# A change to a kernel

A Trainium2 kernel in raw Bass. Each change is traced through the code before it is run; then its result is given, and at the end why.

## The inputs

From the reference program:

~~~python
D_MODEL = 1024
BATCH = 1
SEQ = 1024
DEPTH = 1
D_POOL = D_MODEL
POOL_WINDOWS = (2, 4, 8, 16)
POOL_GROUPS = len(POOL_WINDOWS)
POOL_GROUP_WIDTH = D_POOL // POOL_GROUPS
D_SSM = D_MODEL
SSM_GROUP = 16
SSM_GROUPS = D_SSM // SSM_GROUP
SSM_STATE = 64
DT_MIN = 1e-3
DT_MAX = 1e-1
RMS_EPS = 1e-6
IN_SPLITS = (D_POOL, 2 * D_POOL, 2 * D_POOL + D_SSM, 2 * D_POOL + 2 * D_SSM,
             2 * D_POOL + 2 * D_SSM + D_MODEL)
IN_COLS = 2 * D_POOL + 2 * D_SSM + 2 * D_MODEL
kernel_name = 'hybrid_pool_s5_gated_block'
_drawn_inputs = setup_inputs
def setup_inputs(seed: int = 0) -> dict:
    key = jax.random.key(seed)
    ks = jax.random.split(key, 24)
    f32 = jnp.float32
    def nrm(k, shape, s):
        return jax.random.normal(k, shape, f32) * s
    G, P, H = SSM_GROUPS, SSM_STATE, SSM_GROUP
    n_idx = jnp.arange(P, dtype=f32)
    return {
        'x': nrm(ks[0], (BATCH, SEQ, D_MODEL), 1.0),
        'c': nrm(ks[1], (BATCH, D_MODEL), 1.0),
        'w_ada': nrm(ks[2], (DEPTH, D_MODEL, 3 * D_MODEL), 0.5 * D_MODEL ** -0.5),
        'b_ada': nrm(ks[3], (DEPTH, 3 * D_MODEL), 0.02),
        'norm_pre': 1.0 + nrm(ks[4], (DEPTH, D_MODEL), 0.02),
        'norm_post': 1.0 + nrm(ks[5], (DEPTH, D_MODEL), 0.02),
        'w_in': nrm(ks[6], (DEPTH, D_MODEL, IN_COLS), D_MODEL ** -0.5),
        'pool_w': nrm(ks[7], (DEPTH, POOL_GROUPS, POOL_GROUP_WIDTH, POOL_GROUP_WIDTH),
                      POOL_GROUP_WIDTH ** -0.5),
        'pool_scale': 1.0 + nrm(ks[8], (DEPTH, D_POOL), 0.02),
        'ssm_a_re': -0.5 + nrm(ks[9], (DEPTH, G, P), 0.01),
        'ssm_a_im': math.pi * n_idx + nrm(ks[10], (DEPTH, G, P), 0.01),
        'ssm_log_dt': jax.random.uniform(ks[11], (DEPTH, G), f32,
                                         math.log(DT_MIN), math.log(DT_MAX)),
        'ssm_b_re': nrm(ks[12], (DEPTH, G, P, H), (2 * H) ** -0.5),
        'ssm_b_im': nrm(ks[13], (DEPTH, G, P, H), (2 * H) ** -0.5),
        'ssm_c_re': nrm(ks[14], (DEPTH, G, H, P), P ** -0.5),
        'ssm_c_im': nrm(ks[15], (DEPTH, G, H, P), P ** -0.5),
        'ssm_d': nrm(ks[16], (DEPTH, G, H), 0.5),
        'glu_w': nrm(ks[17], (DEPTH, D_SSM, D_SSM), D_SSM ** -0.5),
        'glu_b': nrm(ks[18], (DEPTH, D_SSM), 0.02),
        'w_branch_pool': nrm(ks[19], (DEPTH, D_POOL, D_MODEL), D_POOL ** -0.5),
        'w_branch_ssm': nrm(ks[20], (DEPTH, D_SSM, D_MODEL), D_SSM ** -0.5),
        'w_out': nrm(ks[21], (DEPTH, D_MODEL, D_MODEL), D_MODEL ** -0.5),
    }
def setup_inputs(seed=0):
    import zlib
    import numpy as np
    out = dict(_drawn_inputs(seed))
    spreads = {}
    factors = {'norm_pre': 6.655,
     'norm_post': 22.46,
     'pool_scale': 25.821,
     'ssm_a_re': 64.0,
     'ssm_a_im': 43.256,
     'ssm_log_dt': 50.68,
     'ssm_b_re': 61.04,
     'ssm_b_im': 61.2,
     'ssm_c_re': 59.496,
     'ssm_c_im': 61.12,
     'glu_w': 6.216,
     'glu_b': 64.0}
    for name, (base, spread) in spreads.items():
        noise = np.random.default_rng([zlib.crc32(name.encode()), seed]).standard_normal(out[name].shape)
        drawn = base * np.exp(spread * noise) if base else spread * noise
        out[name] = __import__('jax').numpy.asarray(drawn.astype(out[name].dtype))
    for name, factor in factors.items():
        out[name] = (out[name] * factor).astype(out[name].dtype)
    return out
~~~

## The kernel

This version passes the check below. Parts that the changes do not touch are left out, as marked.

~~~python
from contextlib import ExitStack
import concourse.bass as bass
from concourse import mybir
from concourse.alu_op_type import AluOpType as ALU
ACT = mybir.ActivationFunctionType
F32 = mybir.dt.float32
F32R = mybir.dt.float32r
I32 = mybir.dt.int32
P = 128
D = 1024
KT = D // P
SEQ = 1024
CH = 8
NC = SEQ // CH
HALF = 512
G = 64
SG = 16
NS = 64
GB = P // SG
# ... lines 20 to 27 left out
for a in range(0, KT, 2):
    HOST += [("up", a), ("zp", a), ("us", a + 1), ("up", a + 1), ("zp", a + 1), ("us", a + 2) if a < 6 else ("gs", 4)]
HOST += [("gs", 5)]
for a in range(0, KT, 2):
    HOST += [("gp", a), ("bp", a), ("gp", a + 1), ("ga", a), ("ga", a + 1), ("bp", a + 1)]
for a in range(KT):
    HOST += [("zs", a), ("gl", a)]
HOST += [("gs", 6), ("gs", 7)] + [("bs", n) for n in range(KT)]
FIRST = [("gs", n) for n in range(KT)] + [("zs", 0)]
PAIRS = [("us", a) for a in range(0, KT, 2)] + [("gp", a) for a in range(0, KT, 2)] + [("zs", a) for a in (1, 3, 5)]
NP = len(PAIRS)
USES, JOBS = list(FIRST), list(FIRST)
for m in range(KT):
    USES += [("up", m), ("zp", m)]
    JOBS += [("up", m)] + ([("pp", m - 2), ("pp", m - 1)] if m in (2, 4, 6) else []) + [("zp", m)]
# ... lines 43 to 56 stand in the diff
S_ORDER = [(j, i) for j in range(NP) for i in (P1, P2, P6, P5, P7, P4, P3)]
S_POS = {u: n for n, u in enumerate(S_ORDER)}
RING, BANKS = 8, 5
ADDS = {P6: 1, P2: 2, P7: 3, P4: 5, P5: 6, P3: 7}
# ... lines 61 to 69 left out
def previous(p):
    if p == 4:
        return JOB[USES[0]]
# ... lines 73 to 87 left out
        self.eng, self.sem, self.k = eng, sem, 0
# ... lines 89 to 96 left out
def build(nc, x, c_d, cols_d, consts_d, a_re_d, a_im_d, log_dt_d, bc_d, w_ada_d, wstream_d, pool_d, w_out_d, out):
    ctx = ExitStack()
    with ctx:
        def sem(name):
            return ctx.enter_context(nc.semaphore(name))
        def psum(name):
            return ctx.enter_context(nc.psum_tensor(name, [P, 2 * HALF], F32))
        cur = [-(-nc.sbuf_base // 64) * 64]
        def at(name, shape, offset, dt=F32):
            return nc.alloc_sbuf_tensor_at(name, shape, dt, offset=offset)
# ... lines 107 to 128 left out
        gt = [new(f"gt{s}", [P, SEQ]) for s in range(2)]
# ... lines 130 to 135 left out
        cur[0] = a_at + 24 * TILE
        def hb(q, k):
            return bop[:, 2 * (k // 4):2 * (k // 4) + 2, q, k % 4, :]
        def halves(ap):
            return ap.rearrange("p (f m) -> p f m", f=2)
# ... lines 141 to 155 left out
        y_raw = at("y_raw", big, b_at)
# ... lines 157 to 198 left out
        y_act = ssm("y_act", [P, GB, NC])
# ... lines 200 to 220 left out
        r8 = new("r8", [P, KT, GB])
        stat = new("stat", [P, 6, 8])
        ones = at("ones", [P, P], cur[0])
# ... lines 224 to 229 stand in the diff
        npre, b_ada = cols[:, 0:8], cols[:, 8:32]
        npost, pscale, glu_b = cols[:, 32:40], cols[:, 40:48], cols[:, 48:56]
        ident = consts[:, 0:128]
# ... lines 233 to 242 stand in the diff
        coef_d = scratch("coef_d", [KT, P, GB * CF])
        b12_d = scratch("b12_d", [4, P, HALF])
        win_d = scratch("win_d", [KT, P, SEQ])
        wout_d = scratch("wout_d", [KT, P, SEQ])
        cos_d = scratch("cos_d", [KT // 2, P, SEQ])
        sin_d = scratch("sin_d", [KT // 2, P, SEQ])
        k_d = scratch("k_d", [KT, SG, GB, CH, SG])
        u_d = scratch("u_d", [KT, P, SEQ])
        y_d = scratch("y_d", [KT, P, SEQ])
        yp_d = scratch("yp_d", [KT, P, SEQ])
        m1_d = scratch("m1_d", [KT, P, SEQ])
        gs_d = scratch("gs_d", [KT, P, SEQ])
        gp_d = scratch("gp_d", [KT, P, SEQ])
        zs_d = scratch("zs_d", [KT, P, SEQ])
        pair_d = {"us": u_d, "gp": gp_d, "zs": zs_d}
        def two(name):
            return [sem(name + "0"), sem(name + "1")]
        small_in = sem("small_in")
        ada_in = [sem(f"ada_in{q}") for q in range(KT)]
# ... lines 262 to 268 stand in the diff
        x_sums, x_var, x_root, x_scaled = sem("x_sums"), sem("x_var"), sem("x_root"), sem("x_scaled")
        h_ready, h_done = sem("h_ready"), sem("h_done")
        b12_stored, b12_in, b12_hi, b12_lo = (sem("b12_stored"), sem("b12_in"), sem("b12_hi"),
# ... lines 272 to 277 left out
        pair_in = two("pair_in")
        pair_sum, pair_hi, pair_lo = sem("pair_sum"), sem("pair_hi"), sem("pair_lo")
        st_done, copied, added, func_done = sem("st_done"), sem("copied"), sem("added"), sem("func_done")
        pair_stored = two("pair_stored")
# ... lines 282 to 287 left out
        win_in, wout_in, taps_in, tables_in, u_loaded = (sem("win_in"), sem("wout_in"), sem("taps_in"),
                                                         two("tables_in"), two("u_loaded"))
# ... lines 290 to 292 left out
        y_done, y_taken, y_stored = sem("y_done"), sem("y_taken"), sem("y_stored")
        pw_in, pw_hi_done, pw_ready = sem("pw_in"), sem("pw_hi_done"), sem("pw_ready")
        pooled, pool_hi_done, pool_lo_done = sem("pooled"), sem("pool_hi_done"), sem("pool_lo_done")
        yp_stored = two("yp_stored")
        gs_stored = two("gs_stored")
        zs_stored = sem("zs_stored")
        y_loaded = sem("y_loaded")
        m1_stored = two("m1_stored")
        in_hi_done, in_lo_done = sem("in_hi_done"), sem("in_lo_done")
# ... lines 302 to 308 stand in the diff
        o_sums, o_var, o_root, o_ready = sem("o_sums"), sem("o_var"), sem("o_root"), sem("o_ready")
        out_stored = two("out_stored")
        block = ctx.enter_context(nc.Block())
# ... lines 312 to 320 stand in the diff
            tt, stt, ts = nc.vector.tensor_tensor, nc.vector.scalar_tensor_tensor, nc.vector.tensor_scalar
            var, root, r, t = stat[:, 1, cols_], stat[:, 2, cols_], stat[:, 3, cols_], stat[:, 4, cols_]
            steps.do(nc.vector.reciprocal(r, root))
            steps.do(tt(t, r, r, ALU.mult))
            steps.do(stt(t, t, -0.5, var, ALU.mult, ALU.mult))
            steps.do(stt(t, t, 1.5, r, ALU.add, ALU.mult))
# ... lines 327 to 378 left out
        def exp(steps, out_, in_, width):
            do = steps.do
            tt, stt, ts = nc.vector.tensor_tensor, nc.vector.scalar_tensor_tensor, nc.vector.tensor_scalar
# ... lines 382 to 406 left out
        def reduced_angles(steps):
            do, stt = steps.do, nc.vector.scalar_tensor_tensor
# ... lines 409 to 417 left out
        def sine(steps):
            do = steps.do
            tt, stt, ts = nc.vector.tensor_tensor, nc.vector.scalar_tensor_tensor, nc.vector.tensor_scalar
# ... lines 421 to 427 left out
        def cos_sin(steps):
            do = steps.do
            tt, stt, ts = nc.vector.tensor_tensor, nc.vector.scalar_tensor_tensor, nc.vector.tensor_scalar
# ... lines 431 to 516 left out
        def _(sp):
            def load_w(p):
                if p >= 2:
                    sp.wait_ge(raw_free[p % 2], p // 2)
                sp.dma_start(raw[p % 2][:, :, :], wstream_d[HOST.index(USES[p])]).then_inc(raw_in[p % 2], 16)
# ... lines 522 to 524 left out
            def load_pair(j):
# ... lines 526 to 532 left out
                kind, a = PAIRS[j]
# ... lines 534 to 569 left out
            def load_cfp(e):
                for q in range(2):
                    half_p = slice(NS * q, NS * q + NS)
                    sp.dma_start((cfp if e == 0 else cfp_a)[half_p, :, :], coef_d[2 * e + q][half_p, :].rearrange("p (g f) -> p g f", f=CF)[:, :, IO:CF]).then_inc(cfp_in, 16)
            def made(chunk):
                kind, b = chunk
# ... lines 576 to 586 left out
                else:
# ... lines 588 to 590 left out
                    for j in range(CH):
                        sp.dma_start(k_d[b][:, :, j, :], ks[SG * j:SG * j + SG, :, :]).then_inc(k_stored, 16)
                    if b + 1 < KT:
                        load_cf(b + 1)
            def store_pair(j):
                kind, a = PAIRS[j]
# ... lines 597 to 600 left out
                sp.dma_start(pair_d[kind][a], gt[j % 2][:, :]).then_inc(pair_stored[j % 2], 16)
                sp.dma_start(pair_d[kind][a + 1], rt[j % 2][:, :]).then_inc(pair_stored[j % 2], 16)
# ... lines 603 to 609 left out
            sp.wait_ge(job_out[slot(("zs", 0))], evicted(("zs", 0)))
            sp.dma_start(zs_d[0], gt[0][:, :]).then_inc(zs_stored, 16)
            for j in range(NP):
# ... lines 613 to 618 left out
                if j == NP - 1:
# ... lines 620 to 627 left out
                    for p in (len(FIRST), len(FIRST) + 1):
                        sp.dma_start(raw[p % 2][:, :, :], wstream_d[HOST.index(USES[p])]).then_inc(raw_in[p % 2], 16)
# ... lines 630 to 635 left out
            def load_u(b):
                src = u_d[b].rearrange("(g h) (t c) -> t h g c", h=SG, t=CH)
                for t in range(CH):
                    sp.dma_start(u_in[b % 2][SG * t:SG * t + SG, :, :], src[t]).then_inc(u_loaded[b % 2], 16)
            def load_wout(b):
                sp.dma_start(wout[:, :, :, :].rearrange("p g t h -> p (g t h)"), wout_d[b]).then_inc(wout_in, 16)
            def load_taps(b):
                for t in range(CH):
                    sp.dma_start(taps[SG * t:SG * t + SG, :, 0:CH - t, :], k_d[b][:, :, t:CH, :]).then_inc(taps_in, 16)
            def load_tables(b):
                src = slice(NS * (b % 2), NS * (b % 2) + NS)
                for dst, table in ((cos_t[b % 2], cos_d[b // 2]), (sin_t[b % 2], sin_d[b // 2])):
                    for r in range(2):
# ... lines 649 to 659 stand in the diff
            load_wout(0)
            pair_read(NP - 1)
            for s in range(2):
# ... lines 663 to 679 stand in the diff
                if not last:
                    load_win(m + 1)
                if m:
# ... lines 683 to 685 left out
                    if not last:
                        load_u(m + 1)
# ... lines 688 to 697 stand in the diff
                if m + 2 < KT:
                    sp.wait_ge(cos_stored, 16 * (m // 2 + 2))
# ... lines 700 to 705 stand in the diff
                sp.dma_start(yp_in[n], yp_d[n]).then_inc(tile_in[n], 16)
            for n in range(FROM_TILE):
                if n == 3:
                    sp.wait_ge(y_done, KT - 1)
                    sp.wait_ge(sq_ready, KT - 1)
                load_yp(n)
# ... lines 712 to 723 stand in the diff
            sp.wait_ge(job_out[slot(("pp", 7))], evicted(("pp", 7)))
            load_gp(0)
            load_w(p + 3)
            sp.wait_ge(y_stored, 16 * CH * KT)
            sp.wait_ge(in_lo_done, KT)
            sp.wait_ge(zs_stored, 32)
# ... lines 730 to 743 stand in the diff
                if n + 1 < KT:
                    load_gp(n + 1)
# ... lines 746 to 752 stand in the diff
                sp.wait_ge(gated, KT - 1 + n)
                sp.dma_start(gt[n][:, :], gs_d[n]).then_inc(g_in[n], 16)
            for n in range(KT):
                sp.wait_ge(in_lo_done, 2 * KT + n + 1)
                sp.dma_start(wo_raw[:, n, :], w_out_d[n * P:n * P + P, :]).then_inc(tile_in[n], 16)
            for n in range(KT):
                if n + 3 < KT:
                    load_w(USE["bs", n + 3])
                sp.wait_ge(m_lo_done, n + 1)
                if n + 2 < KT:
                    sp.dma_start(rt[n % 2][:, :], m1_d[n + 2]).then_inc(reload_in[n % 2], 16)
                    sp.dma_start(gt[n % 2][:, :], gs_d[n + 2]).then_inc(g_in[n % 2], 16)
# ... lines 765 to 779 left out
        def _(act):
            fn = nc.scalar.activation
            def split_hi(p):
                act.wait_ge(raw_in[p % 2], 16 * (p // 2) + 16)
                if previous(p) is not None:
                    act.wait_ge(mm_done, previous(p) + 1)
                fn((wx_hi if p == 2 else w_hi[p % 2])[:, :, :], raw[p % 2][:, :, :], ACT.Copy).then_inc(hi_done, 1)
            act.wait_ge(c_in, 16)
            fn(silu_row[:, :], silu_row[:, :], ACT.Silu).then_inc(silu_ready, 1)
            act.wait_ge(small_in, 16 * 5)
            fn(glub[:, :], glu_b, ACT.Copy, scale=0.5)
            for half_ in range(2):
                for t in range(4 * half_, 4 * half_ + 4):
# ... lines 793 to 795 left out
                    fn(gt[t % 2][:, :], x_tok[:, t, :], ACT.Square, accum_out=stat[:, 0, t:t + 1]).then_inc(x_sums, 1)
                act.wait_ge(x_var, half_ + 1)
                cols4 = slice(4 * half_, 4 * half_ + 4)
                fn(stat[:, 2, cols4], stat[:, 1, cols4], ACT.Sqrt).then_inc(x_root, 1)
            split_hi(0)
            split_hi(1)
            for k in range(KT):
# ... lines 803 to 807 left out
                fn(hb(0, k), halves(h_full[k][:, :]), ACT.Copy).then_inc(h_hi_done, 1)
            split_hi(2)
            act.wait_ge(h_done, KT)
            def evac(u, dst, func, **kw):
                act.wait_ge(mm_done, JOB[u] + 1)
# ... lines 813 to 815 left out
                fn(dst, src, func, **kw).then_inc(job_out[slot(u)], 1)
            def t_high(k):
                act.wait_ge(b12_stored, 16 * 4)
                act.wait_ge(t_made, 4 * k + 4)
                fn(t_hi[:, k, :, :], t_f[:, k, :, :], ACT.Copy).then_inc(t_hi_done, 1)
# ... lines 821 to 835 left out
            def pair_high(j, i):
# ... lines 837 to 842 left out
                if o >= RING:
                    act.wait_ge(st_done, S_POS[divmod(o - RING, 7)] + 1)
                elif o >= 4:
                    act.wait_ge(mm_done, JOB[FIRST[-1 if o < 6 else -2]] + 1)
# ... lines 847 to 850 left out
                fn(r_hi[o % RING // 4][:, o % 4, :].rearrange("p (k m) -> p k m", m=P), src, ACT.Copy).then_inc(pair_hi, 1)
            def copy_p1(j):
# ... lines 853 to 857 left out
                act.wait_ge(st_done, S_POS[j, P1] + 1)
                fn(gt[j % 2][:, 0:HALF], banks[S_POS[j, P1] % BANKS], ACT.Copy).then_inc(copied, 1)
            def prep_out(chunk):
# ... lines 861 to 866 left out
                fn(win_new[:, :, :].rearrange("p g q -> p (g q)"), psa[:, :], ACT.Copy).then_inc(win_ready, 1)
                act.wait_ge(a_done, b + 1)
                act.wait_ge(k_stored, 16 * CH * b)
                fn(ks[:, :, :].rearrange("p g h -> p (g h)"), psb[:, 0:P], ACT.Copy).then_inc(k_taken, 1)
# ... lines 871 to 879 left out
            for j in range(NP):
                kind, a = PAIRS[j]
# ... lines 882 to 894 left out
                else:
                    act.wait_ge(b12_in, 16 * 4)
                    fn(bop[:, 1, 0, :, :], b12[:, :, :], ACT.Copy).then_inc(b12_hi, 1)
                    act.wait_ge(st_done, S_POS[j, P7] + 1)
# ... lines 899 to 901 left out
                if kind != "us":
                    func, scale = (ACT.Tanh, 0.5) if kind == "gp" else (ACT.Silu, 1.0)
                    act.wait_ge(added, 7 * j + 6)
                    fn(rt[j % 2][:, :], rt[j % 2][:, :], func, scale=scale).then_inc(func_done, 1)
                    act.wait_ge(added, 7 * j + 7)
                    fn(gt[j % 2][:, :], gt[j % 2][:, :], func, scale=scale).then_inc(func_done, 1)
            def swap_x(m):
# ... lines 909 to 911 left out
                fn(sw2[0:NS, :], psa[NS:P, :], ACT.Copy)
                fn(sw2[NS:P, :], psa[0:NS, :], ACT.Copy, scale=-1.0).then_inc(swapped, 1)
            def swap_z(m):
                act.wait_ge(z_ready, m + 1)
                fn(sw[0:NS, :, :], st[NS:P, :, :], ACT.Copy)
                fn(sw[NS:P, :, :], st[0:NS, :, :], ACT.Copy, scale=-1.0).then_inc(swapped, 1)
            def y_out(m):
# ... lines 919 to 924 stand in the diff
                if i and m % 2 == 0:
                    act.wait_ge(mm_done, JOB["pp", m - 1] + 1)
                fn(pool_hi[:, m % 2, :].rearrange("p (t c) -> p t c", c=NC), by_residue(pb if i % 2 == 0 else pa),
                   ACT.Copy).then_inc(pool_hi_done, 1)
            act.wait_ge(st_done, len(S_ORDER))
# ... lines 930 to 932 left out
            for m in range(KT):
                i, p = m // 2, USE["up", m]
                if m:
                    act.wait_ge(pooled, m)
# ... lines 937 to 951 stand in the diff
                split_hi(p + 3)
            act.wait_ge(pooled, KT)
            evac(("zs", 7), pu[:, PAD:], ACT.Silu)
            def in_high(n):
# ... lines 956 to 958 left out
                else:
                    act.wait_ge(job_out[slot(("pp", n))], evicted(("pp", n)))
                    src = rt[n % 2][:, :]
                fn(hb(0, n), halves(src), ACT.Copy).then_inc(in_hi_done, 1)
            for n in range(FROM_TILE):
                in_high(n)
            split_hi(USE["bp", 1])
# ... lines 966 to 973 stand in the diff
            act.wait_ge(y_loaded, 16 * KT)
            for n in range(KT):
# ... lines 976 to 993 stand in the diff
            def wo_high(n):
                act.wait_ge(tile_in[n], 16 * 3 if n < FROM_TILE else 16 * 2)
                fn(wo_hi[n], wo_raw[:, n, :], ACT.Copy).then_inc(in_hi_done, 1)
            for n in range(KT - 1):
# ... lines 998 to 1003 stand in the diff
            act.wait_ge(mm_done, JOB["bs", 7] + 1)
            wo_high(3)
# ... lines 1006 to 1009 left out
            for t in range(CH):
                if t:
                    act.wait_ge(o_sums, t)
                if t < CH - 1:
                    act.wait_ge(mm_done, JOB["out", t] + 1)
                    fn(squares[:, :], ps[slot(("out", t))][:, :], ACT.Square, accum_out=stat[:, 0, t:t + 1]).then_inc(o_sums, 1)
                else:
                    for f in range(2):
                        act.wait_ge(mm_done, JOB["out", t] + 1 + f)
# ... lines 1019 to 1021 left out
                fn(stat[:, 2, t:t + 1], stat[:, 1, t:t + 1], ACT.Sqrt).then_inc(o_root, 1)
        @block.vector
        def _(dve):
            tt, stt = nc.vector.tensor_tensor, nc.vector.scalar_tensor_tensor
# ... lines 1026 to 1028 left out
            def split_lo(p):
                dve.wait_ge(hi_done, SPLIT[USES[p]] + 1)
                hi, lo = (wx_hi, wx_lo) if p == 2 else (w_hi[p % 2], w_lo[p % 2])
                tt(lo[:, :, :], raw[p % 2][:, :, :], hi[:, :, :].bitcast(F32), ALU.subtract).then_inc(raw_free[p % 2], 1)
# ... lines 1033 to 1037 left out
            for half_ in range(2):
                cols4 = slice(4 * half_, 4 * half_ + 4)
                dve.wait_ge(x_sums, 4 * half_ + 4)
                ts(stat[:, 1, cols4], stat[:, 0, cols4], 1.0 / D, EPS, ALU.mult, ALU.add).then_inc(x_var, 1)
# ... lines 1042 to 1049 left out
            dve.wait_ge(silu_ready, 1)
            do(ts(g_col[:, :], b_ada[:, KT:2 * KT], 1.0, None, ALU.add))
            def scale_shift(k):
                dve.wait_ge(ada_in[k], 32)
                rows = ada[:, 2 * (k // 4):2 * (k // 4) + 2, :, k % 4, :]
                row_sum(halves(mod_out[:, 0, :]), rows[:, :, 1, :], mod_acc[:, KT + k:KT + k + 1]).then_inc(mod_acc_done, 1)
                row_sum(halves(mod_out[:, 1, :]), rows[:, :, 0, :], mod_acc[:, k:k + 1]).then_inc(mod_acc_done, 1)
# ... lines 1057 to 1060 left out
            def split_h(k):
                dve.wait_ge(h_hi_done, k + 1)
                tt(hb(1, k), halves(h_full[k][:, :]), hb(0, k).bitcast(F32), ALU.subtract).then_inc(h_done, 1)
# ... lines 1064 to 1285 left out
            def rotate_out(m):
# ... lines 1287 to 1292 left out
                tt(sq[:, :, 1:NC], st[:, :, 0:NC - 1], sw[:, :, 0:NC - 1], ALU.subtract).then_inc(sq_ready, 1)
            def pooled_in(m):
                return pb if m // 2 % 2 == 0 else pa
            def pooling(m):
                i = m // 2
                dve.wait_ge(job_out[slot(("up", m))], evicted(("up", m)))
# ... lines 1299 to 1308 left out
                tt(first(o), pfix[:, :, :], first(pu), ALU.subtract).then_inc(pooled, 1)
            def pool_low(m):
                dve.wait_ge(pool_hi_done, m + 1)
                tt(pool_lo[:, m % 2, :].rearrange("p (t c) -> p t c", c=NC), by_residue(pooled_in(m)),
                   pool_hi[:, m % 2, :].bitcast(F32).rearrange("p (t c) -> p t c", c=NC),
                   ALU.subtract).then_inc(pool_lo_done, 1)
            def yp_out(n):
                dve.wait_ge(mm_done, JOB["pp", n] + 1)
                if n >= 2:
                    dve.wait_ge(yp_stored[n % 2], 16 * (n // 2))
                stt(rt[n % 2][:, :], ps[slot(("pp", n))][:, :], pscale[:, n:n + 1], gt[n % 2][:, :],
                    ALU.mult, ALU.mult).then_inc(job_out[slot(("pp", n))], 1)
            def pool_weights_low(i):
                dve.wait_ge(pw_hi_done, i + 1)
                tt(pw_lo[:, :, :], pw_raw[:, :, :], pw_hi[:, :, :].bitcast(F32), ALU.subtract).then_inc(pw_ready, 1)
# ... lines 1324 to 1342 left out
            def in_low(n):
                dve.wait_ge(in_hi_done, n + 1)
                src = yp_in[n] if n < FROM_TILE else rt[n % 2][:, :]
                tt(hb(1, n), halves(src), hb(0, n).bitcast(F32), ALU.subtract).then_inc(in_lo_done, 1)
# ... lines 1347 to 1351 left out
            def m1_out(n):
                dve.wait_ge(gp_in, 16 * n + 16)
                dve.wait_ge(mm_done, JOB["bp", n] + 1)
                if n >= 2:
                    dve.wait_ge(m1_stored[n % 2], 16 * (n // 2))
                stt(rt[n % 2][:, :], gt[0][:, :], 1.0, ps[slot(("bp", n))][:, :], ALU.add, ALU.mult).then_inc(job_out[slot(("bp", n))], 1)
            def gate_sum(n):
                p = USE["ga", n]
                dve.wait_ge(raw_in[p % 2], 16 * (p // 2) + 16)
                if n:
                    dve.wait_ge(gate_taken, n)
                stt(psa[:, :], raw[p % 2][:, :, :].rearrange("p k m -> p (k m)"), 1.0, silu_row[:, :], ALU.mult, ALU.mult,
                    accum_out=mod_acc[:, n % 2:n % 2 + 1]).then_inc(raw_free[p % 2], 1)
                dve.wait_ge(raw_free[p % 2], p // 2 + 1)
                stt(gate_col[:, n:n + 1], mod_acc[:, n % 2:n % 2 + 1], b_ada[:, n + 16:n + 17],
                    npost[:, n:n + 1], ALU.add, ALU.mult).then_inc(gate_taken, 1)
            def y_low(n):
# ... lines 1369 to 1404 stand in the diff
            def merge(n):
                q, last = n % 2, n == KT - 1
                if last:
# ... lines 1408 to 1410 left out
                dve.wait_ge(mm_done, JOB["bs", n] + 1)
                stt(gt[q][:, :], gt[q][:, :], 1.0, ps[slot(("bs", n))][:, :], ALU.add, ALU.mult).then_inc(job_out[slot(("bs", n))], 1)
                dve.wait_ge(job_out[slot(("bs", n))], evicted(("bs", n)))
                dve.wait_ge(reload_in[q], 16 * (n // 2) + 16)
                tt(rt[q][:, :], gt[q][:, :], rt[q][:, :], ALU.add).then_inc(m_sum, 1)
                if last:
# ... lines 1417 to 1419 left out
                tt(m_lo[:, n, :], rt[q][:, :], m_hi[:, n, :].bitcast(F32), ALU.subtract).then_inc(m_lo_done, 1)
# ... lines 1421 to 1426 left out
            dve.wait_ge(row_ready, 1)
            for t in range(CH):
                one = slice(t, t + 1)
                last = t == CH - 1
                bank = ps[slot(("out", t))]
                dve.wait_ge(o_sums, t + 1 + last)
                if last:
                    do(tt(stat[:, 0, one], stat[:, 0, one], stat[:, 5, one], ALU.add))
                ts(stat[:, 1, one], stat[:, 0, one], 0.25 / D, EPS, ALU.mult, ALU.add).then_inc(o_var, 1)
# ... lines 1436 to 1440 left out
                for n, part in enumerate(parts):
                    stt(gt[t % 2][:, part], bank[:, part], stat[:, 4, one], gate_row[:, part],
                        ALU.mult, ALU.mult).then_inc(job_out[slot(("out", t))], 1)
                    dve.wait_ge(job_out[slot(("out", t))], evicted(("out", t)) + n)
                    dve.wait_ge(reload_in[t % 2], 16 * (5 + t // 2))
                    tt(gt[t % 2][:, part], gt[t % 2][:, part], rt[t % 2][:, part], ALU.add).then_inc(o_ready, 1)
        @block.tensor
        def _(pe):
            mm = nc.tensor.matmul
            h = tuple(lambda k, f, q=q: bop[:, 2 * (k // 4) + f, q, k % 4, :] for q in range(2))
            def plain(hi, lo):
                return tuple(lambda k, f, x=x: x[:, k, f * HALF:f * HALF + HALF] for x in (hi, lo))
            def k_step(u, k, x_hi, x_lo):
                p = USE[u]
                hi, lo = (wx_hi, wx_lo) if p == 2 else (w_hi[p % 2], w_lo[p % 2])
                for q, (a, b) in enumerate(((hi, x_hi), (hi, x_lo), (lo, x_hi))):
                    for f in range(2):
                        last = mm(ps[slot(u)][:, f * HALF:f * HALF + HALF], a[:, k, :], b(k, f),
                                  start=k == 0 and q == 0, stop=k == KT - 1 and q == 2)
# ... lines 1460 to 1467 stand in the diff
                    if split is not None:
                        pe.wait_ge(in_lo_done, split + k + 1)
                    last = k_step(u, k, *xs)
                last.then_inc(mm_done, 1)
            def x_transposed(k):
                if k >= 2:
                    pe.wait_ge(h_ready, k - 1)
                for t in range(CH):
                    last = mm(xt[k % 2][:, t * P:t * P + P], x_tok[:, t, k * P:k * P + P], diag[:, t, :],
                              start=True, stop=True)
                last.then_inc(xt_done, 1)
# ... lines 1479 to 1483 left out
            for k in range(KT):
# ... lines 1485 to 1487 left out
                for n in range(2):
                    last = k_step(("gs", n), k, *h)
                    if k == KT - 1:
                        last.then_inc(mm_done, 1)
            for u in FIRST[2:]:
                product(u, h)
            def part_a(chunk):
# ... lines 1495 to 1499 left out
                for g in range(GB):
                    vg = v[:, g, :, :].rearrange("p j h -> p (j h)")
                    last = nc.tensor.transpose(psa[:, g * P:g * P + P], vg, ident)
                last.then_inc(turned, 1)
                pe.wait_ge(k_taken, b)
                for g in range(GB):
                    vg = v[:, g, :, :].rearrange("p j h -> p (j h)")
                    last = mm(psb[:, g * SG:g * SG + SG], vg, cc[:, g, :], start=True, stop=True)
                last.then_inc(a_done, 1)
# ... lines 1509 to 1513 left out
            def half_product(j, i):
                o = 7 * j + i
                pe.wait_ge(pair_lo, o + 1)
# ... lines 1517 to 1526 stand in the diff
                    if wide_b is None:
                        n = {P5: 0, P6: 1, P7: 2, P4: 3}[i]
                        b_hi, b_lo = t_hi[:, k, n, :], t_lo[:, k, n, :]
                    else:
                        b_hi, b_lo = (bop[:, wide_b, q, k, :] for q in range(2))
                    w = slice(k * P, k * P + P)
                    a_hi, a_lo = r_hi[o % RING // 4][:, o % 4, w], r_lo[o % RING // 4][:, o % 4, w]
                    for q, (a, b) in enumerate(((a_hi, b_hi), (a_hi, b_lo), (a_lo, b_hi))):
                        last = mm(bank, a, b, start=k == 0 and q == 0, stop=k == 3 and q == 2)
                last.then_inc(st_done, 1)
# ... lines 1537 to 1548 stand in the diff
                pe.wait_ge(win_in, 16 * m + 16)
                pe.wait_ge(u_loaded[m % 2], 16 * CH * (m // 2) + 16 * CH)
                pe.wait_ge(x_taken, m)
                for g in range(GB):
                    last = mm(psa[:, g * P:g * P + P], win[:, g, :], u_in[m % 2][:, g, :], start=True, stop=True)
                last.then_inc(x_done, 1)
            def part_c(m):
# ... lines 1556 to 1558 left out
                pe.wait_ge(y_taken, m)
                if m == 0:
                    pe.wait_ge(added, 7 * NP)
                for g in range(GB):
                    mm(psb[:, g * P:g * P + P], taps[:, g, :, :].rearrange("p r h -> p (r h)"), u_in[m % 2][:, g, :],
                       start=True, stop=False)
                    last = mm(psb[:, g * P:g * P + P], wout[:, g, :, :].rearrange("p r h -> p (r h)"), sq[:, g, :],
                              start=False, stop=True)
                last.then_inc(y_done, 1)
# ... lines 1568 to 1574 stand in the diff
                            last = mm(ps[slot(u)][:, f * HALF:f * HALF + HALF], a[:, 2 * q + k, :],
                                      b[:, k, f * HALF:f * HALF + HALF],
                                      start=k == 0 and p == 0, stop=k == 1 and p == 2)
                last.then_inc(mm_done, 1)
            def pool_pair_ready(i):
                pe.wait_ge(pw_ready, i + 1)
                pe.wait_ge(pool_lo_done, 2 * i + 2)
# ... lines 1582 to 1588 stand in the diff
                product(("up", m), h)
                if even and m:
# ... lines 1591 to 1594 left out
                    pool_product(m - 1)
                if m:
# ... lines 1597 to 1603 stand in the diff
            pool_pair_ready(3)
            pool_product(6)
            part_c(7)
            pool_product(7)
            for n in range(KT):
                product(("bp", n), h, 0 if n == 0 else None)
# ... lines 1610 to 1630 stand in the diff
                            pe.wait_ge(m_lo_done, k + 1)
                            pe.wait_ge(in_lo_done, 3 * KT + k + 1)
# ... lines 1633 to 1704 left out
~~~

## The check

Each version is built for the chip and then run in the instruction-level simulator with its race detector on. The run must end, and the outputs must be finite and agree with the reference within bounds. A version can fail by a data race, a semaphore race, a deadlock, NaN or inf, wrong values, a read of memory that it has not written, or a refusal by the build. The simulator fills memory that was never written with NaN and refuses most reads of bytes that still belong to an earlier tile. The race detector takes semaphore waits and drains, with what follows from them, as order. Queue order serves between TensorE's matmuls and transposes, except in the row-tile case below; on another engine it does not order a compute instruction's write after an earlier compute instruction's read, whatever the distance. It also counts as data races, when nothing orders them, two engines on one PSUM bank and 32-partition quadrant, reads included; two matmuls from different row tiles of one tiling mode into one bank and quadrant; and two Pool instructions in which different Q7 cores both read or both write the same 16 partitions, the cores being counted from each operand's start partition. A wait on an engine's compute instruction covers its earlier compute instructions. Most reads of SBUF or PSUM bytes last written under another tensor's name are refused, padding included.

## Change 1, to the kernel above

~~~diff
--- before.py
+++ after.py
@@ -43,14 +43,16 @@
 USES += [("zs", 7)]
 JOBS += [("zs", 7), ("pp", 6), ("pp", 7)]
 for a in range(0, KT, 2):
-    USES += [("bp", a), ("bp", a + 1), ("ga", a), ("ga", a + 1)]
     JOBS += [("bp", a), ("bp", a + 1)]
-for kind in ("gl", "bs"):
-    USES += [(kind, n) for n in range(KT)]
-    JOBS += [(kind, n) for n in range(KT)]
+USES += [("bp", n) for n in range(KT)]
+for a in range(0, KT, 2):
+    USES += [("gl", a), ("gl", a + 1), ("ga", a), ("ga", a + 1)]
+USES += [("bs", n) for n in range(KT)]
+JOBS += [("gl", n) for n in range(KT)] + [("bs", n) for n in range(KT)]
 JOBS += [("out", t) for t in range(KT)]
 USE = {u: p for p, u in enumerate(USES)}
 JOB = {u: j for j, u in enumerate(JOBS)}
+SLOT = [j if j < 3 else (j - 1) % 2 for j in range(len(JOBS))]
 SPLIT = {u: s for s, u in enumerate([u for u in USES if u[0] != "ga"])}
 FROM_TILE = 6
 P1, P2, P6, P5, P3, P4, P7 = range(7)
@@ -224,6 +226,7 @@
         pw_raw = new("pw_raw", [P, 4, P])
         gate_row = at("gate_row", [P, D], cur[0])
         silu_row = at("silu_row", [P, D], cur[0])
+        zs_t = [gt[1], at("zs_t", [P, SEQ], cur[0])]
         pw_hi = new("pw_hi", [P, 4, P], F32R)
         pw_lo = new("pw_lo", [P, 4, P], F32R)
         assert cur[0] <= nc.sbuf_usable_end, cur[0]
@@ -233,10 +236,10 @@
         sign = consts[:, 128:129]
         inv_n = consts[:, 149:213].rearrange("p (g t c) -> p g t c", t=CH, c=2)
         dmask = consts[:, 213:229]
-        ps = [psum("ps0"), psum("ps1")]
         psa = psum("psa")
+        ps = [psum("ps0"), psum("ps1"), psa]
         psb = psum("psb")
-        banks = [ps[1][:, 0:HALF], ps[1][:, HALF:D], ps[0][:, 0:HALF], ps[0][:, HALF:D], psb[:, HALF:D]]
+        banks = [psb[:, HALF:D], ps[1][:, 0:HALF], ps[0][:, 0:HALF], ps[0][:, HALF:D], ps[1][:, HALF:D]]
         xt = [psa, psb]
         def scratch(name, shape):
             return nc.dram_tensor(name, shape, F32).ap()
@@ -262,7 +265,7 @@
         tile_in = [sem(f"tile_in{n}") for n in range(KT)]
         raw_in, raw_free = two("raw_in"), two("raw_free")
         hi_done, mm_done = sem("hi_done"), sem("mm_done")
-        job_out = two("job_out")
+        job_out = two("job_out") + [sem("job_out2")]
         c_in, silu_ready, mod_ready = sem("c_in"), sem("silu_ready"), sem("mod_ready")
         mod_acc_done = sem("mod_acc_done")
         xt_done, h_hi_done = sem("xt_done"), sem("h_hi_done")
@@ -302,7 +305,7 @@
         gate_taken, diag_ready, row_done, row_ready = (sem("gate_taken"), sem("diag_ready"),
                                                        sem("row_done"), sem("row_ready"))
         reload_in = two("reload_in")
-        gp_in, zs_in = sem("gp_in"), sem("zs_in")
+        gp_in, zs_in = sem("gp_in"), two("zs_in")
         gated, yz_done = sem("gated"), sem("yz_done")
         g_in = two("g_in")
         m_sum, m_hi_done, m_lo_done = sem("m_sum"), sem("m_hi_done"), sem("m_lo_done")
@@ -312,9 +315,9 @@
         def by_residue(z):
             return z[:, PAD:].rearrange("p (c t) -> p t c", t=CH)
         def slot(u):
-            return JOB[u] % 2
+            return SLOT[JOB[u]]
         def evicted(u):
-            return JOB[u] // 2 + 1
+            return SLOT[:JOB[u] + 1].count(slot(u))
         x_view = x.rearrange("o (c t) d -> (o t) c d", t=CH)
         o_view = out.rearrange("o (c t) d -> (o t) c d", t=CH)
         def newton(steps, cols_, factor):
@@ -649,11 +652,6 @@
                         sp.dma_start(dst[NS * r:NS * r + NS, :, :].rearrange("p g c -> p (g c)"), table[src]).then_inc(tables_in[b % 2], 16)
             def load_pw(i):
                 sp.dma_start(pw_raw[:, :, :], pool_d[i]).then_inc(pw_in, 16)
-            def store_y(b):
-                sp.wait_ge(y_taken, b + 1)
-                dst = y_d[b].rearrange("(g h) (t c) -> t h g c", h=SG, t=CH)
-                for r in range(CH):
-                    sp.dma_start(dst[CH - 1 - r], y_act[SG * r:SG * r + SG, :, :]).then_inc(y_stored, 16)
             def store_yp(n):
                 sp.wait_ge(job_out[slot(("pp", n))], evicted(("pp", n)))
                 sp.dma_start(yp_d[n], rt[n % 2][:, :]).then_inc(yp_stored[n % 2], 16)
@@ -663,17 +661,17 @@
                 sp.wait_ge(pair_stored[s], 32 * 2)
             load_win(0)
             load_u(0)
+            load_w(USE["up", 1])
+            load_w(USE["zp", 1])
+            sp.wait_ge(st_done, len(S_ORDER))
+            load_tables(0)
             store_pair(NP - 1)
+            load_cfp(1)
+            load_pw(0)
             sp.wait_ge(taps_zero, 1)
             load_taps(0)
-            sp.wait_ge(st_done, len(S_ORDER))
-            load_tables(0)
-            load_cfp(1)
-            load_pw(0)
             load_u(1)
             load_tables(1)
-            load_w(USE["up", 1])
-            load_w(USE["zp", 1])
             for m in range(KT):
                 i, p, last = m // 2, USE["up", m], m == KT - 1
                 sp.wait_ge(x_done, m + 1)
@@ -688,10 +686,6 @@
                 if m >= 2 and m % 2 == 0:
                     store_yp(m - 2)
                     store_yp(m - 1)
-                    sp.wait_ge(pw_ready, i)
-                    load_pw(i)
-                if m:
-                    store_y(m - 1)
                 load_w(p + 4)
                 for chunk in TABLE_AT.get(m, ()):
                     made(chunk)
@@ -700,6 +694,9 @@
                     sp.wait_ge(sin_stored, 16 * (m // 2 + 2))
                     sp.wait_ge(sq_ready, m + 1)
                     load_tables(m + 2)
+                if m % 2 and not last:
+                    sp.wait_ge(pw_ready, i + 1)
+                    load_pw(i + 1)
                 load_w(p + 5)
             def load_yp(n):
                 sp.wait_ge(yp_stored[n % 2], 16 * (n // 2) + 16)
@@ -712,32 +709,28 @@
             sp.wait_ge(job_out[slot(("zs", 7))], evicted(("zs", 7)))
             sp.dma_start(zs_d[7], pu[:, PAD:]).then_inc(zs_stored, 16)
             sp.wait_ge(mm_done, JOB["pp", 7] + 1)
-            sp.dma_start(silu_row[:, :], c_d).then_inc(c_in, 16)
-            store_y(KT - 1)
             def load_gp(n):
                 sp.dma_start(gt[0][:, :], gp_d[n]).then_inc(gp_in, 16)
             def load_zs(n):
-                sp.dma_start(gt[1][:, :], zs_d[n]).then_inc(zs_in, 16)
+                sp.dma_start(zs_t[n % 2][:, :], zs_d[n]).then_inc(zs_in[n % 2], 16)
             p = USE["bp", 0]
             for s in range(2):
                 sp.wait_ge(pair_stored[s], 32 * ((NP + 1 - s) // 2))
             sp.wait_ge(job_out[slot(("pp", 7))], evicted(("pp", 7)))
             load_gp(0)
-            load_w(p + 3)
             sp.wait_ge(y_stored, 16 * CH * KT)
             sp.wait_ge(in_lo_done, KT)
             sp.wait_ge(zs_stored, 32)
             for n in range(KT):
                 sp.dma_start(y_raw[:, n, :], y_d[n]).then_inc(y_loaded, 16)
             load_zs(0)
+            load_zs(1)
             for n in range(KT):
-                if n:
-                    load_w(p + 2 * n + 3)
-                load_w(p + 2 * n + 4)
+                load_w(p + n + 4)
                 if n >= 4:
-                    for k in (2 * n - 7, 2 * n - 6):
+                    for k in (2 * n - 6, 2 * n - 5):
                         if k < KT:
-                            sp.wait_ge(yz_done, k)
+                            sp.wait_ge(yz_done, k - 1)
                             load_zs(k)
                 sp.wait_ge(job_out[slot(("bp", n))], evicted(("bp", n)))
                 sp.dma_start(m1_d[n], rt[n % 2][:, :]).then_inc(m1_stored[n % 2], 16)
@@ -746,7 +739,9 @@
             for n in range(2):
                 sp.wait_ge(m1_stored[n], 16 * 4)
                 sp.dma_start(rt[n][:, :], m1_d[n]).then_inc(reload_in[n], 16)
-            for p in range(USE["gl", 3], USE["bs", 3]):
+            sp.wait_ge(yz_done, KT)
+            sp.dma_start(silu_row[:, :], c_d).then_inc(c_in, 16)
+            for p in range(USE["bp", 0] + KT + 4, USE["bs", 3]):
                 load_w(p)
             for n in range(2):
                 sp.wait_ge(gs_stored[n], 16 * 4)
@@ -919,6 +914,11 @@
                 act.wait_ge(y_done, m + 1)
                 act.wait_ge(y_stored, 16 * CH * m)
                 fn(y_act[:, :, :].rearrange("p g c -> p (g c)"), psb[:, :], ACT.Gelu_apprx_tanh).then_inc(y_taken, 1)
+            def store_y(m):
+                act.wait_ge(y_taken, m + 1)
+                dst = y_d[m].rearrange("(g h) (t c) -> t h g c", h=SG, t=CH)
+                for r in range(CH):
+                    act.dma_start(dst[CH - 1 - r], y_act[SG * r:SG * r + SG, :, :]).then_inc(y_stored, 16)
             def pool_high(m):
                 i = m // 2
                 act.wait_ge(pooled, m + 1)
@@ -937,15 +937,17 @@
                 evac(("up", m), by_residue(pu), ACT.Copy)
                 split_hi(p + 2)
                 swap_x(m)
+                if m:
+                    y_out(m - 1)
+                pool_high(m)
+                swap_z(m)
                 if m % 2 == 0:
                     act.wait_ge(pw_in, 16 * i + 16)
                     if i:
                         act.wait_ge(mm_done, JOB["pp", m - 1] + 1)
                     fn(pw_hi[:, :, :], pw_raw[:, :, :], ACT.Copy).then_inc(pw_hi_done, 1)
                 if m:
-                    y_out(m - 1)
-                pool_high(m)
-                swap_z(m)
+                    store_y(m - 1)
                 if m >= 2:
                     act.wait_ge(job_out[slot(("pp", m - 2))], evicted(("pp", m - 2)))
                 evac(("zp", m), gt[m % 2][:, :], ACT.Silu)
@@ -966,8 +968,7 @@
             y_out(KT - 1)
             for n in range(FROM_TILE, KT):
                 in_high(n)
-            act.wait_ge(c_in, 32)
-            fn(silu_row[:, :], silu_row[:, :], ACT.Silu).then_inc(silu_ready, 1)
+            store_y(KT - 1)
             following = [("bp", n) for n in range(2, KT)] + [("gl", 0), ("gl", 1)]
             split_hi(USE[following[0]])
             split_hi(USE[following[1]])
@@ -976,18 +977,17 @@
                 fn(y_hi[:, n, :], y_raw[:, n, :], ACT.Copy).then_inc(in_hi_done, 1)
             for u in following[2:]:
                 split_hi(USE[u])
+            act.wait_ge(c_in, 32)
+            fn(silu_row[:, :], silu_row[:, :], ACT.Silu).then_inc(silu_ready, 1)
             for n in range(KT):
                 act.wait_ge(yz_done, KT)
                 act.wait_ge(job_out[slot(("bp", 7))], evicted(("bp", 7)))
                 if n >= 2:
                     act.wait_ge(gated, n - 1)
                 evac(("gl", n), gt[n % 2][:, :], ACT.Tanh, scale=0.5, bias=glub[:, n:n + 1])
-                split_hi(USE["gl", n] + 2)
+                split_hi(USE[("gl", n + 2) if n + 2 < KT else ("bs", n + 2 - KT)])
                 act.wait_ge(gated, n + 1)
                 fn(hb(0, n), halves(y_raw[:, n, :]), ACT.Copy).then_inc(in_hi_done, 1)
-                if n == 4:
-                    act.wait_ge(row_done, 1)
-                    fn(gate_row[:, :], psa[:, :], ACT.Copy).then_inc(row_ready, 1)
             def m_high(n):
                 act.wait_ge(m_sum, n + 1)
                 fn(m_hi[:, n, :], rt[n % 2][:, :], ACT.Copy).then_inc(m_hi_done, 1)
@@ -998,6 +998,9 @@
                 if n < KT - 2:
                     split_hi(USE["bs", n] + 2)
                 m_high(n)
+                if n == 4:
+                    act.wait_ge(row_done, 1)
+                    fn(gate_row[:, :], psa[:, :], ACT.Copy).then_inc(row_ready, 1)
             act.wait_ge(raw_free[1], len(USES) // 2)
             for n in range(3):
                 wo_high(n)
@@ -1369,36 +1372,34 @@
                 dve.wait_ge(in_hi_done, KT + n + 1)
                 tt(y_lo[:, n, :], y_raw[:, n, :], y_hi[:, n, :].bitcast(F32), ALU.subtract).then_inc(in_lo_done, 1)
             def yz(n):
-                dve.wait_ge(zs_in, 16 * n + 16)
+                dve.wait_ge(zs_in[n % 2], 16 * (n // 2) + 16)
                 dve.wait_ge(in_lo_done, KT + n + 1)
-                stt(y_raw[:, n, :], gt[1][:, :], 0.5, y_raw[:, n, :], ALU.mult, ALU.mult).then_inc(yz_done, 1)
-            split_lo(USE["bp", 1])
-            dve.wait_ge(silu_ready, 2)
+                stt(y_raw[:, n, :], zs_t[n % 2][:, :], 0.5, y_raw[:, n, :], ALU.mult, ALU.mult).then_inc(yz_done, 1)
             for n in range(KT):
-                if n >= 4:
-                    yz(2 * n - 8)
-                if n:
-                    split_lo(USE[("bp", n + 1) if n + 1 < KT else ("gl", 0)])
-                gate_sum(n)
+                split_lo(USE[("bp", n + 1) if n + 1 < KT else ("gl", 0)])
                 if n == 3:
                     for k in range(KT):
                         y_low(k)
                 if n >= 4:
+                    yz(2 * n - 8)
                     yz(2 * n - 7)
                 m1_out(n)
             split_lo(USE["gl", 1])
+            dve.wait_ge(yz_done, KT)
+            for n in range(KT):
+                dve.wait_ge(job_out[slot(("gl", n))], evicted(("gl", n)))
+                stt(y_raw[:, n, :], gt[n % 2][:, :], 1.0, y_raw[:, n, :], ALU.add, ALU.mult).then_inc(gated, 1)
+                split_lo(USE[("gl", n + 2) if n + 2 < KT else ("bs", n + 2 - KT)])
+                dve.wait_ge(in_hi_done, 2 * KT + n + 1)
+                dve.wait_ge(gated, n + 1)
+                tt(hb(1, n), halves(y_raw[:, n, :]), hb(0, n).bitcast(F32), ALU.subtract).then_inc(in_lo_done, 1)
+                if n == 0:
+                    dve.wait_ge(silu_ready, 2)
+                gate_sum(n)
             dve.wait_ge(gate_taken, KT)
             nc.vector.memset(ones[:, :], 1.0).then_inc(diag_ready, 1)
             for k in range(KT):
                 ts(gate_row[:, k * P:k * P + P], ident, gate_col[:, k:k + 1], None, ALU.mult).then_inc(diag_ready, 1)
-            dve.wait_ge(yz_done, KT)
-            for n in range(KT):
-                dve.wait_ge(job_out[slot(("gl", n))], evicted(("gl", n)))
-                stt(y_raw[:, n, :], gt[n % 2][:, :], 1.0, y_raw[:, n, :], ALU.add, ALU.mult).then_inc(gated, 1)
-                split_lo(USE["gl", n] + 2)
-                dve.wait_ge(in_hi_done, 2 * KT + n + 1)
-                dve.wait_ge(gated, n + 1)
-                tt(hb(1, n), halves(y_raw[:, n, :]), hb(0, n).bitcast(F32), ALU.subtract).then_inc(in_lo_done, 1)
             def wo_low(n):
                 dve.wait_ge(in_hi_done, 3 * KT + n + 1)
                 tt(wo_lo[:, n, :], wo_raw[:, n, :], wo_hi[n].bitcast(F32), ALU.subtract).then_inc(in_lo_done, 1)
@@ -1460,8 +1461,8 @@
                 return last
             def begin(u):
                 pe.wait_ge(raw_free[USE[u] % 2], USE[u] // 2 + 1)
-                if JOB[u] >= 2:
-                    pe.wait_ge(job_out[slot(u)], JOB[u] // 2)
+                if evicted(u) > 1:
+                    pe.wait_ge(job_out[slot(u)], evicted(u) - 1)
             def product(u, xs, split=None):
                 begin(u)
                 for k in range(KT):
@@ -1517,10 +1518,9 @@
                 n = S_POS[j, i]
                 if n >= BANKS:
                     free(*S_ORDER[n - BANKS])
-                elif n == 0:
-                    pe.wait_ge(job_out[1], len(FIRST) // 2)
-                elif n == 2:
-                    pe.wait_ge(job_out[0], (len(FIRST) + 1) // 2)
+                elif n in (1, 2):
+                    s = 2 - n
+                    pe.wait_ge(job_out[s], SLOT[:len(FIRST)].count(s))
                 bank = banks[n % BANKS]
                 wide_b = {P1: 0, P2: 2, P3: 3}.get(i)
                 for k in range(4):
@@ -1537,12 +1537,12 @@
             pe.wait_ge(t_done, 4)
             for j in range(NP):
                 half_product(j, P1)
+                half_product(j, P2)
                 part_a(CHUNK_AT.get((j - 1, "b")))
-                half_product(j, P2)
                 half_product(j, P6)
                 half_product(j, P5)
+                half_product(j, P7)
                 part_a(CHUNK_AT.get((j, "a")))
-                half_product(j, P7)
                 half_product(j, P4)
                 half_product(j, P3)
             def part_b(m):
@@ -1568,7 +1568,7 @@
             def pool_product(n):
                 u = ("pp", n)
                 q = n % 2
-                pe.wait_ge(job_out[slot(u)], JOB[u] // 2)
+                pe.wait_ge(job_out[slot(u)], evicted(u) - 1)
                 for k in range(2):
                     for p, (a, b) in enumerate(((pw_hi, pool_hi), (pw_hi, pool_lo), (pw_lo, pool_hi))):
                         for f in range(2):
@@ -1582,7 +1582,7 @@
             pe.wait_ge(b12_lo, 1)
             pe.wait_ge(k_taken, KT)
             for n in range(7 * NP - BANKS, 7 * NP):
-                if n % BANKS in (0, 1):
+                if n % BANKS in (2, 3):
                     free(*S_ORDER[n])
             for m in range(KT):
                 even = m % 2 == 0
@@ -1597,7 +1597,7 @@
                     part_c(m - 1)
                 if m == 0:
                     for n in range(7 * NP - BANKS, 7 * NP):
-                        if n % BANKS in (2, 3):
+                        if n % BANKS in (1, 4):
                             free(*S_ORDER[n])
                 product(("zp", m), h)
             product(("zs", 7), h)
@@ -1610,21 +1610,21 @@
             y = plain(y_hi, y_lo)
             for n in range(KT):
                 product(("gl", n), y, KT if n == 0 else None)
+            for n in range(KT):
+                product(("bs", n), h, 2 * KT if n == 0 else None)
                 if n == 3:
                     pe.wait_ge(diag_ready, KT + 1)
                     for f in range(2):
                         last = mm(psa[:, f * HALF:f * HALF + HALF], ones[:, :], gate_row[:, f * HALF:f * HALF + HALF],
                                   start=True, stop=True)
                     last.then_inc(row_done, 1)
-            for n in range(KT):
-                product(("bs", n), h, 2 * KT if n == 0 else None)
             def out_tile(t, k, f, first, final):
                 for q, (a, b) in enumerate(((m_hi, wo_hi[k]), (m_hi, wo_lo[:, k, :]), (m_lo, wo_hi[k]))):
                     ins = mm(ps[slot(("out", t))][:, f * HALF:f * HALF + HALF], a[:, k, t * P:t * P + P],
                              b[:, f * HALF:f * HALF + HALF], start=first and q == 0, stop=final and q == 2)
                 return ins
             for t in range(CH):
-                pe.wait_ge(job_out[slot(("out", t))], JOB["out", t] // 2)
+                pe.wait_ge(job_out[slot(("out", t))], evicted(("out", t)) - 1)
                 if t < CH - 1:
                     for k in range(KT):
                         if t == 0:
~~~

### Trace

1. Hunks in order.
- USES/JOBS: the eight "bp" weights come first, then gl,gl,ga,ga four times, then bs. JOBS order is unchanged. New table SLOT.
- `zs_t`: gt[1] plus a [P, SEQ] tile at `cur[0]`, the address of silu_row and gate_row.
- PSUM: psa becomes ps[2], used by one job; `banks` is permuted.
- Semaphores: job_out gets a third member, zs_in becomes two.
- `slot`/`evicted` read SLOT.
- SP: store_y moves to ACT; load order, load_pw place, load_zs, c_d load and load_w range change.
- ACT: store_y, pw_hi after swap_z, later Silu of the row, row copy moves into the bs loop.
- DVE: gate_sum moves into the gl loop, diag after it.
- PE: `begin`, first bank waits, part_a places, pair-end bank waits, row matmul in the bs loop.

2. SLOT. FIRST has 9 jobs: gs0..gs7, zs0 are j=0..8. SLOT = 0,1,2, then (j-1)%2: j=3 gives 0, j=4 gives 1, j=8 gives 1. Job 2 (gs2) uses psa. Counts among the first nine: slot 0 has j=0,3,5,7 = 4; slot 1 has 1,4,6,8 = 4; slot 2 has 1. `evicted(zs0)` = 4. `begin` for gs3: evicted 2, waits job_out[0]>=1. Right.

3. Does psa as gs2 collide with x_transposed, where `xt = [psa, psb]`? h_full[k] is produced from xt[k%2] by an engine, and gs2 is issued after the loop over k, in `for u in FIRST[2:]`. The k loop issues k_step of gs0/gs1 for k=7, which needs h, hence h_done, for k=7; the printed split chain is `h_ready` → `hb(0,k)` → h_done. xt evacuation precedes h_full. The PE wait per k is in lines 1485-1487, left out, but gs0's k=6 operand comes from the xt[0] evacuation, so psa was read before h is used. It closes provided that wait stands there, as correctness of the operand requires.

4. Next user of psa after gs2: part_a's transposes into psa (lines 1495-1499 partly left out). part_a now comes for j=0 with CHUNK_AT (0,"a") after P7. Does anything order it after gs2's eviction? PE job gs3.. wait for slots 0 and 1 only. gs2's eviction by ACT `evac` counts on job_out[2]. ACT evicts in program order FIRST: gs2 before gs3, and zs0 last. The half_product with n=1 waits job_out[1]>=4 (zs0, evicted last by the same ACT). A wait on an engine's compute instruction covers its earlier compute instructions, so gs2's eviction is covered. n=2 waits s=0 for 4. Closed before any part_a, as P1, P2, P6 precede. `t_done` preparation before the loop is separate.

5. Bank n=0 is now `psb[:, HALF:D]`, no wait. Before, banks[4] was psb's upper half, first used with n=4 without a wait; it is free after xt[1]. The other psb user before pairs is `x_transposed` through xt[1]; lines 1509-1513 and 1479-1483 are left out. Closed on the printed lines.

6. S_ORDER per pair is P1,P2,P6,P5,P7,P4,P3; PE order is now P1,P2,P6,P5,P7,P4,P3, unchanged among themselves. n>=5 uses free(S_ORDER[n-5]). copy_p1 reads banks[S_POS%5]. Consistent. Bank halves: n=1 ps[1] lower, n=4 ps[1] upper; n=4 has no wait, but PE already waited job_out[1] at n=1. n=2 and 3 are ps[0]; n=3 is covered by n=2. Closed.

7. End of pairs: 7*NP with NP = 4+4+3 = 11, 77 halves; last n 72..76, n%5 = 2,3,4,0,1. up0 is job 9: SLOT (9-1)%2 = 0, ps[0], banks 2 and 3. The pre-loop free is for n%5 in (2,3). zp0 is job 10, slot 1, ps[1], banks 1 and 4; the free is in m==0 before zp. psb upper is bank 0; part_c(0) waits `added >= 7*NP`. part_b(0) uses psa: part_a's users are done, since `k_taken >= KT` and the hidden waits apply. Fits.

8. Job parity for the rest. up0: evicted = 5; begin waits job_out[0]>=4. Every later `evicted` counts by slot, and each job increments once. "out" 7 increments twice, as the last. Also `evicted(("out", t)) + n`. JOBS count: 9 + per m. Fine. Does any remaining line use JOB//2 or job_out parity? The left-out lines cannot be told; the free of `JOB[FIRST[-1 if o<6 else -2]]` is about mm_done, unaffected.

9. Weight ring. USES positions: bp0 = p. FIRST 9 + 16 (up,zp) + zs7 makes 26, so bp0 = 26 if nothing hidden sits between; line 41-43 begins with `USES += [("zs", 7)]`, so USE[zs7]=25, bp0=26. bp n = 26+n, gl0=34, gl1=35, ga0=36, ga1=37, gl2=38, gl3=39, ga2=40 ... gl6=46, gl7=47, ga6=48, ga7=49, bs0=50. Total 58, `len(USES)//2` = 29. Parity: gl n and ga n share n%2; bs0=50 even. SP loads: the m loop does load_w(p+4), load_w(p+5) with p=USE[up,m]=9+2m; m=7: 27, 28. So bp1 and bp2 are loaded there, and 26 at m=6. load_w(p+3) = 29 was removed with its line! New loop: load_w(p+n+4) for n=0..7: 30..37. Then range(26+12=38, USE[bs,3]=53). Then 53.. via `load_w(USE["bs", n+3])`. Is 29 loaded? At m=6: p=21, loads 25, 26; m=7: p=23, loads 27, 28.

10. Recount of step 9: formerly load_w(p+3) with p = 26 loaded 29, and the n loop loaded p+4=30 at n=0, then p+2n+3=31, 32 and so on. Now 29 would have no printed load. up,1 and zp,1 preloads are 11, 12; m=0: 13, 14. Thus m=7 gives 27 and 28. Is the loop at m=0 preceded by 9 and 10 (the `len(FIRST)` pair)? Yes. So the printed count has 29 missing unless a left-out line loads it. Line 712 hunk: `load_w(p + 3)` appears as a context line still in the kernel, and the diff marks `-            load_w(p + 3)`. The old text around `load_gp(0)` shows it in the left-kept part; it is removed there. Then 29 = USE[bp,3].

11. Question: does the new ordering of `following` need 29? ACT: split_hi(USE[bp,2]) = 28, split_hi(bp3) = 29: waits raw_in[1] >= 16*14+16 = 240. Loads on raw[1] are odd p: 1,3,...,29 is the 15th, 240. With 29 skipped, 31 (load_w(p+5) at n=1) would be the 15th. 12. Correction of steps 9 and 10: `load_w(p + 3)` stands after `load_gp(0)` as an unmarked context line, and it is also printed in the kernel. So 29 is loaded and the sequence 27, 28, 29, 30..37, 38..52 is unbroken.

13. SP against DVE in the bp loop. SP trip n does load_w(30+n), which waits for the split of 28+n = bp(n+2), DVE's first act in trip n+1. At n=4, load_w(34) needs raw_free[0]>=17, given by split_lo(bp6) in DVE trip 5, ahead of yz(2). load_zs(2) waits yz_done>=1 and reuses zs_t[0] after yz(0). load_gp(n+1) is ahead of m1_out(n+1). Trip 7: load_w(37) waits for split_lo(gl1), after the DVE loop. No cycle.

14. zs_t[1] lies on silu_row and on pw_hi/pw_lo. load_zs(1) follows `mm_done` of pp7; c_d is written under silu_row's name after yz_done>=8. Names and order hold.

15. The gl loop. SP's first load there is load_w(38), 38 = gl2: `sp.wait_ge(raw_free[p % 2], p // 2)`, raw_free[0]>=19. Even uses 0..34 are 18 increments; the 19th is use 36 = ga0, given by gate_sum(0). Where is gate_sum(0) on DVE? Trip n=0 runs the `gated` stt, then `split_lo(USE[("gl", n + 2) ...])` = split_lo(38), and only after the hb(1,0) subtract `gate_sum(n)`.

16. Can split_lo(38) finish before gate_sum(0)? It waits hi_done for gl2. ACT's split_hi(38), in its own gl trip 0, waits raw_in[0] >= 16*19+16 = 320, the 20th load of raw[0]. That load is load_w(38), held for raw_free[0]>=19. DVE's queue is in order, so gate_sum(0) is never reached. The old bp loop ran gate_sum(0) before split_lo(bp2), its raw[0] successor. Other increments of raw_free cannot help: those still to come on raw_free[0] are split_lo(38)'s own and ones behind it in DVE's in-order queue.

17. The rest, briefly. store_y on ACT waits y_taken, and the next y_out waits y_stored. The row copy of psa follows row_done in ACT bs trip 4, while PE issues the matmul after bs3. These come after the stall or close.

18. Forecast: the cycle SP load_w(38) → DVE gate_sum(0) → DVE split_lo(38) → ACT split_hi(38) → SP load_w(38) is met on every schedule. No race was found before it, so the run is expected to stop there.

Verdict before the run: it deadlocks (chance of passing: 4 in 100).

### Result

The version deadlocked.

~~~text
DeadlockException: Deadlock detected!
simulate(): machine quiescent with 6 timeline(s) still parked — deadlock:
  Core 0: SP waits for DVE, DVE waits for ACT, ACT waits for SP.
  Core 0: SP is stuck at I-799 (DMACopy, kernel.py:524): raw_free1 (Sem120) is 14 and must be >= 15. DVE I-3562 (TensorTensor, kernel.py:1035) would add 1, but DVE is stuck at it; 14 more instructions would add to it.
  Core 0: DVE is stuck at I-3562 (TensorTensor, kernel.py:1035): hi_done (Sem121) is 29 and must be >= 30. ACT I-1878 (Activation, kernel.py:781) would add 1, but comes 1 instruction after I-1877, where ACT is stuck; 20 more instructions would add to it.
  Core 0: ACT is stuck at I-1877 (EventSemaphore, just before kernel.py:781): raw_in1 (Sem118) is 224 and must be >= 240. SP I-799 (DMACopy, kernel.py:524) would add 16, but SP is stuck at it; 13 more instructions would add to it.
  Core 0: PL is stuck at I-8609 (EventSemaphore): barrier_Pool_Activation_PE_DVE_SP_gather (Sem96) is 0 and must be >= 4. ACT I-8600 (Drain, just after kernel.py:1025) would add 1, but comes 127 instructions after I-1877, where ACT is stuck; 3 more instructions would add to it.
  Core 0: PE is stuck at I-7119 (EventSemaphore, just before kernel.py:1459): raw_free1 (Sem120) is 14 and must be >= 15. DVE I-3562 (TensorTensor, kernel.py:1035) would add 1, but DVE is stuck at it; 14 more instructions would add to it.
~~~

## Trying a fix

Steps 9 to 11 found it; step 12 wrongly withdrew it. SP's `load_w(31)` needs raw_free1 15, DVE's split of use 29 needs hi_done 30, and ACT needs 240 on raw_in1: load 29 is missing. Steps 15 and 16 hold too: `gate_sum(n)` follows its successor's split.

~~~diff
--- before.py
+++ after.py
@@ -719,4 +719,5 @@
             sp.wait_ge(job_out[slot(("pp", 7))], evicted(("pp", 7)))
             load_gp(0)
+            load_w(p + 3)
             sp.wait_ge(y_stored, 16 * CH * KT)
             sp.wait_ge(in_lo_done, KT)
@@ -1390,11 +1391,11 @@
                 dve.wait_ge(job_out[slot(("gl", n))], evicted(("gl", n)))
                 stt(y_raw[:, n, :], gt[n % 2][:, :], 1.0, y_raw[:, n, :], ALU.add, ALU.mult).then_inc(gated, 1)
+                if n == 0:
+                    dve.wait_ge(silu_ready, 2)
+                gate_sum(n)
                 split_lo(USE[("gl", n + 2) if n + 2 < KT else ("bs", n + 2 - KT)])
                 dve.wait_ge(in_hi_done, 2 * KT + n + 1)
                 dve.wait_ge(gated, n + 1)
                 tt(hb(1, n), halves(y_raw[:, n, :]), hb(0, n).bitcast(F32), ALU.subtract).then_inc(in_lo_done, 1)
-                if n == 0:
-                    dve.wait_ge(silu_ready, 2)
-                gate_sum(n)
             dve.wait_ge(gate_taken, KT)
             nc.vector.memset(ones[:, :], 1.0).then_inc(diag_ready, 1)
~~~

Load 29 waits only for the split of 27, in DVE's first `bp` trip. With `gate_sum(n)` ahead of the split, use 36 frees raw[0] for 38, and each later pair follows ring order up to 51. `silu_ready` needs no load beyond 37. The remaining risk is a hidden race or alias in code that the run never reached: the later row matmul, or `zs_t` over `silu_row`. Passing looks likely. Chance of passing: 82 in 100.

The patched version passed the check.

The run confirms the two hunks together; neither ran alone, and the patched version was not run on a chip. They cure both cycles. The `silu_ready` wait holds nothing back in trip 0: ACT runs that Silu before its evacuation of ("gl", 0), which DVE has already waited for. `gate_sum(n)` could also stand at the trip's head. The forecast's "code that the run never reached" is partly false: `load_zs(1)` precedes the load where SP stopped.

## Why change 1 failed

The deciding rule is the ring arithmetic in the code. `load_w(p)` for p >= 2 waits until the earlier uses of half `p % 2` have been released, so each use of a half must be loaded, and released, before the next one can be. Before the change, the removed line together with the loop that followed it kept the sequence of loads unbroken.

The second fault breaks the same rule on the releasing side. The half of ("gl", n + 2) is freed by `gate_sum(n)` alone, so in one in-order queue that call has to come before the split of the use that follows it on the half. The old bp loop kept that order.

The waits are the program's own, so a chip would hang too (not run); the Trainium skill's page on debugging hangs lists unsatisfiable semaphore waits as a cause.

The trace in hindsight. The outcome was reached by a wrong cause. Steps 9 to 11 had the real one; step 12 withdrew it: "`load_w(p + 3)` stands after `load_gp(0)` as an unmarked context line". The diff prints it with a minus. Step 10 already wavered with "a context line still in the kernel". Step 13's "No cycle" is therefore false. Step 18's "is met on every schedule" and "the run is expected to stop there" are false: SP stopped earlier, so no schedule reaches that cycle. The cycle of steps 15 and 16 holds by recount (19 even uses 0 to 36, the last freed by `gate_sum(0)`), but no run showed it; the patched version lacks it. Step 3 rested on left-out waits.

To carry over. When a change shifts the index base of a ring's loads, list every use number that is loaded, removed lines counted as removed, and follow one missing number through the load's, the splitter's and the consumer's waits. When it moves a release, check that no in-order queue places the release behind a step that needs the load it frees.
